# A change to a kernel

A Trainium2 kernel in raw Bass. Each change is traced through the code before it is run; then its result is given, and at the end why.

## The inputs

From the reference program:

~~~python
D_MODEL = 1024
BATCH = 1
SEQ = 256
DEPTH = 2
N_META = 16
D_ATTN = D_MODEL // 2
D_RNN = D_MODEL - D_ATTN
N_HEADS = 8
QK_NOPE = 64
QK_ROPE = 32
QK_HEAD = QK_NOPE + QK_ROPE
V_HEAD = D_ATTN // N_HEADS
Q_LORA = 384
KV_LORA = 256
ROPE_BASE = 10000.0
N_RNN_BLOCKS = 8
RNN_BLOCK = D_RNN // N_RNN_BLOCKS
CONV_W = 4
LRU_C = 8.0
D_FF = 2816
N_EXPERTS = 8
TOP_K = 2
D_FF_EXPERT = 1408
Q_BLOCK = 128
EPS = 1e-6
N_DENSE = (DEPTH + 1) // 2
N_MOE = DEPTH // 2
SPLITS = (Q_LORA, Q_LORA + KV_LORA, Q_LORA + KV_LORA + QK_ROPE, Q_LORA + KV_LORA + QK_ROPE + D_RNN)
D_IN = Q_LORA + KV_LORA + QK_ROPE + 2 * D_RNN
kernel_name = "hymba_mla_rglru_moe_trunk"
~~~

The reference program's inputs, by name, type and shape:

~~~text
x: float32 [1, 256, 1024]
positions: int32 [1, 256]
meta_tokens: float32 [16, 1024]
norm_mix_g: float32 [2, 1024]
w_in: float32 [2, 1024, 1696]
q_norm_g: float32 [2, 384]
w_uq: float32 [2, 384, 768]
kv_norm_g: float32 [2, 256]
w_ukv: float32 [2, 256, 1024]
q_head_g: float32 [2, 96]
k_head_g: float32 [2, 96]
conv_w: float32 [2, 4, 512]
conv_b: float32 [2, 512]
w_a: float32 [2, 8, 64, 64]
b_a: float32 [2, 512]
w_i: float32 [2, 8, 64, 64]
b_i: float32 [2, 512]
lru_lambda: float32 [2, 512]
attn_out_g: float32 [2, 512]
rnn_out_g: float32 [2, 512]
w_out: float32 [2, 1024, 1024]
norm_ffn_g: float32 [2, 1024]
ffn_w_gate: float32 [1, 1024, 2816]
ffn_w_up: float32 [1, 1024, 2816]
ffn_w_down: float32 [1, 2816, 1024]
router_w: float32 [1, 1024, 8]
moe_w_gate: float32 [1, 8, 1024, 1408]
moe_w_up: float32 [1, 8, 1024, 1408]
moe_w_down: float32 [1, 8, 1408, 1024]
~~~

## The kernel

This version passes the check below. Parts that the changes do not touch are left out, as marked.

~~~python
import concourse.bass as bass
from concourse import mybir
from concourse.alu_op_type import AluOpType as ALU
from contextlib import ExitStack, contextmanager
import numpy as np
F32 = mybir.dt.float32
F32R = mybir.dt.float32r
I32 = mybir.dt.int32
U32 = mybir.dt.uint32
ACT = mybir.ActivationFunctionType
AX = mybir.AxisListType
P = 128
D = 1024
KD = D // P
SEQ, NMETA = 256, 16
T = SEQ + NMETA
DEPTH = 2
DH2 = D // 2
CH = DH2 // P
NH, NOPE, ROPE = 8, 64, 32
QKH = NOPE + ROPE
VH = DH2 // NH
QL, KVL = 384, 256
QC, KVC = QL // P, KVL // P
# ... lines 25 to 28 left out
NE, FE = 8, 1408
# ... lines 30 to 32 left out
RAW = 4
# ... lines 34 to 37 left out
HALF_A = 6 * P
HALF_B = FE - HALF_A
# ... lines 40 to 49 left out
C_OWN = C_LATK + 1
# ... lines 51 to 76 left out
ROWS = {}
# ... lines 78 to 84 left out
def columns(inputs):
    c = np.zeros((P, P), np.float32)
    for name, (first, per) in ROWS.items():
        a = inputs["q_head_g" if name == "q_rope_g" else name]
        if name == "q_rope_g":
            c[:, first:first + DEPTH] = np.tile(a[:, NOPE:QKH], (1, P // ROPE)).T
# ... lines 91 to 100 left out
def first_token(l):
    return TILES[tiles(l)[0]][0]
class Block:
    def __init__(self, bank, order, before, per_order=0, per_before=0):
        self.bank, self.order, self.before = bank, order, before
# ... lines 106 to 108 left out
    def emptied(self, i=0):
# ... lines 110 to 112 left out
        self.order, self.before, self.blocks, self.turn = 0, [0] * 8, {}, 0
    def add(self, name, bank=None):
# ... lines 115 to 129 left out
    def link(self, ins):
        ins.then_inc(self.sem, 1)
        self.n += 1
        self.eng.wait_ge(self.sem, self.base + self.n)
# ... lines 134 to 142 left out
PARTS = 4
MIX_SPLIT = 23
# ... lines 145 to 148 left out
W_IN_PIECES = [(0, m * P, P) for m in range(QC)] + [(1, 0, P), (1, P, P), (1, KVL + ROPE - QKH, QKH)]
# ... lines 150 to 163 left out
N_FF = 2 * (FF // GC) + KD
MIX0 = [0, PER_MIX + N_FF]
SPLIT0 = [0, MIX_SPLIT + 2 * N_FF]
# ... lines 167 to 274 left out
def build(nc, ins, out):
# ... lines 276 to 278 left out
    with ExitStack() as ctx:
        def sem(name):
            return ctx.enter_context(nc.semaphore(name))
        def sb(name, shape, dt=F32, to=ctx):
            return to.enter_context(nc.sbuf_tensor(name, shape, dt))
# ... lines 284 to 290 left out
        u32 = sb("u32", [P, KD, T])
# ... lines 292 to 314 left out
        rsb = sb("rsb", [P, T])
# ... lines 316 to 321 left out
        gt = sb("gt", [P, CH, T], to=mixer)
        xc = sb("xc", [P, CH, T], to=mixer)
        ta = sb("ta", [P, CH, T], to=mixer)
# ... lines 325 to 334 left out
        cq = sb("cq", [P, QC, T], to=latent)
# ... lines 336 to 390 left out
        filled = sem("filled")
        emptied = [sem(f"emptied{b}") for b in range(8)]
        x_in = [sem(f"x{n}_in") for n in range(PARTS)]
        first_in = [sem(f"first{n}_in") for n in range(PARTS - 1)]
# ... lines 395 to 411 left out
        squares = sem("squares")
# ... lines 413 to 432 left out
        gsq_done = sem("gsq_done")
        ginner = sem("ginner")
        gtanh = sem("gtanh")
        osq_done = sem("osq_done")
        rnn_done = sem("rnn_done")
# ... lines 438 to 489 left out
        def col(name, l, k=0, rows=slice(0, P)):
            first, per = ROWS[name]
            n = first + l * per + k
            return vec[rows, n:n + 1]
# ... lines 494 to 498 left out
        def bank(b, rows=slice(0, P), cols=slice(0, T)):
            return ps[rows, b.bank, cols]
# ... lines 501 to 552 left out
        def matmul3(pe, dst, w, xs, start, stop, swap=False):
            (wh, wl), (xh, xl) = w, xs
            pe.matmul(dst, wh, xh, start=start, stop=False, skip_group_check=True)
            pe.matmul(dst, wh, xl, start=False, stop=False, skip_group_check=True)
            return pe.matmul(dst, wl, xh, start=False, stop=stop, skip_group_check=True)
# ... lines 558 to 564 left out
        def _(sp):
# ... lines 566 to 570 left out
            def mixer_loads(l):
                pieces = {0: 4, 1: 7, 2: 9, 3: 11, 6: 13, 7: 15, 8: 17, 9: 19, 10: 21, 11: 23}
                for j in range(PER_MIX):
# ... lines 574 to 590 left out
                    if not l and not j:
                        for m in range(PARTS):
                            v = slice(2 * m, 2 * m + 2)
                            if m:
                                sp.dma_start(hT[:, v, :], ins["tokens"][:, v, :]).then_inc(x_in[m], 16)
                            sp.dma_start(slot_of(n, k, c)[:, v, :], src[:, v, :])                              .then_inc(landed[n % RAW] if m == PARTS - 1 else first_in[m], 16)
# ... lines 597 to 601 left out
                    if j == 3:
# ... lines 603 to 606 left out
                        for kind, name in enumerate(("w_a", "w_i")):
                            for s in range(2):
                                r = slice(64 * s, 64 * s + 64)
# ... lines 610 to 634 left out
            def expert_loads(done):
                with sp.Fori(0, NE) as e:
                    for j in range(PER_EXPERT):
                        n = MOE0 + j
                        freed(n, need_lo=MOES0 + 2 * (j - RAW + 1) + EP * (e + done))
                        if j < 8:
                            hf, kind, kk = j // 4, j // 2 % 2, j % 2
                            c0, c = (0, HALF_A) if hf == 0 else (HALF_A, HALF_B)
                            src = eg[kind][bass.ds(e, 1), :, 4 * kk:4 * kk + 4, c0:c0 + c]
# ... lines 644 to 659 left out
        def _(pool):
# ... lines 661 to 673 left out
            r = slice(0, P)
# ... lines 675 to 720 left out
            for l in range(DEPTH):
# ... lines 722 to 727 left out
                own = con[:, C_OWN:C_OWN + NH].rearrange("p (h o) -> p h o", o=1).to_broadcast([P, NH, VH])
                v0 = vt[:, 0, :].rearrange("p (h d) -> p h d", h=NH)
                pool.tensor_tensor(v0, v0, own, ALU.mult).then_inc(v0_done, 1)
# ... lines 731 to 800 left out
        def _(act):
# ... lines 802 to 812 left out
            def split(s, land, src, i=0, chunks=0):
                if land == MIX0[0] and s < PARTS - 1:
# ... lines 815 to 819 left out
                elif s >= SPL:
                    old = [(l, s - SPL - SPLIT0[l]) for l in range(DEPTH) if 0 <= s - SPL - SPLIT0[l] < PARTS - 1]
                    if old:
                        act.wait_ge(part_used, (PARTS - 1) * old[0][0] + old[0][1] + 1)
# ... lines 824 to 826 left out
            def mix(l, *js):
                for j in js:
                    split(SPLIT0[l] + j, *mix_piece(l, j))
            def ff(c, i=0, chunks=0):
                split(FFS0 + c, *ff_piece(c), i, chunks)
            def take(b, dst, func=ACT.Copy, rows=slice(0, P), cols=slice(0, T), done=None, i=0, **kw):
                act.wait_ge(filled, b.ready(i))
                act.activation(dst, bank(b, rows, cols), func, **kw).then_inc(emptied[b.bank], 1)
            def chunk(phase, c, c0, split_it=True):
                act.wait_ge(h_done, KD * phase + c + 1)
                l, g = divmod(phase, 2)
                if split_it:
                    act.activation(uhi[:, c, c0:T], hT[:, c, c0:T], ACT.Copy,
                                   scale=col(("norm_mix_g", "norm_ffn_g")[g], l, c)).then_inc(uhi_done, 1)
                dst = u32 if split_it else qT
                act.activation(dst[:, c, c0:T], hT[:, c, c0:T], ACT.Square).then_inc(nsq_done, 1)
            def root_all(b, dst, n, done):
                act.wait_ge(filled, b.ready())
                act.activation(dst, bank(b), ACT.Sqrt, bias=eps[:, :], scale=1.0 / n).then_inc(emptied[b.bank], 1)
                act.wait_ge(emptied[b.bank], b.before + 1)
                mark().then_inc(done, 1)
            def root_rows(b, rows):
                act.wait_ge(filled, b.ready())
                act.activation(rr[0:rows, :], bank(b, slice(0, rows)), ACT.Sqrt, bias=eps[0:rows, :])\
# ... lines 851 to 853 left out
            def first_high(c):
                act.wait_ge(x_in[c // 2], 16)
                act.activation(uhi[:, c, :], hT[:, c, :], ACT.Copy, scale=col("norm_mix_g", 0, c)).then_inc(uhi_done, 1)
            def first_squares(cs):
                for c in cs:
                    act.activation(u32[:, c, :], hT[:, c, :], ACT.Square).then_inc(nsq_done, 1)
            def tables():
# ... lines 861 to 865 left out
                act.activation(spt[:, 1, :], spt[:, 0, :], ACT.Exp, scale=-1.0).then_inc(splus_e, 1)
# ... lines 867 to 870 left out
            def tokens_high(hf):
                for t in range(2):
                    b = B["ut", t, hf]
                    act.wait_ge(filled, b.ready())
                    v = slice(t * D + hf * 512, t * D + hf * 512 + 512)
                    act.activation(uhi[:, :, :].rearrange("p k t -> p (k t)")[:, v], ps[:, b.bank, :], ACT.Copy)                       .then_inc(tok_hi, 1)
            act.wait_ge(vec_in, 16)
            for m in range(PARTS):
# ... lines 879 to 882 left out
            mix(0, PARTS, PARTS + 1, PARTS + 2)
            for l in range(DEPTH):
                c0 = first_token(l)
                if l:
                    mix(l, 0, 1)
                    chunk(2, KD - 2, 0)
                    chunk(2, KD - 1, 0)
                    mix(l, 2, 3, PARTS, PARTS + 1, PARTS + 2)
                take(B[l, "n1part"], rsb[:, :])
                root_all(B[l, "n1ss"], rsb[:, :], ROPE * D, n1_root)
                for k, (name, c) in enumerate(IN_BLOCKS[:NB - CH]):
                    if (name, c) == ("xr", 2):
# ... lines 895 to 901 stand in the diff
                    if (name, c) == ("xr", 2):
                        if not l:
                            tables()
                        mark(ACT.Tanh)
                def query_ropes():
                    for j in range(2):
                        b = B[l, "qro", j]
                        act.wait_ge(filled, b.ready())
                        act.activation(ksq[:, 4 + j, :], bank(b), ACT.Copy, scale=col("q_rope_g", l))
                        act.activation(u32[:, 4 + j, :], bank(b), ACT.Square).then_inc(emptied[b.bank], 1)
                def pairs(name, dst, sq, js):
                    for j in js:
                        b = B[l, name, j]
                        act.wait_ge(filled, b.ready())
                        for i in range(2):
                            act.activation(dst[0:NOPE, 2 * j + i, :], bank(b, slice(NOPE * i, NOPE * (i + 1))), ACT.Copy)
                        act.activation(sq[:, j, :], bank(b), ACT.Square).then_inc(emptied[b.bank], 1)
                query_ropes()
                pairs("qn", qT, u32, range(2))
                act.wait_ge(hba_done, 1)
                for name, dst, bias in (("wa", ta, hba), ("wi", tb, hbi)):
                    for c in range(CH):
# ... lines 924 to 926 left out
                        act.activation(dst[:, c, :], bank(b), ACT.Tanh, bias=bias[:, n:n + 1], scale=0.5)\
# ... lines 928 to 931 left out
                def decay_exp():
                    for c in range(CH):
                        n = l * CH + c
                        act.activation(xr[:, c, 0:T], ta[:, c, :], ACT.Exp, bias=nsp4[:, n:n + 1], scale=nsp4[:, n:n + 1])
                    mark().then_inc(decay_done, 1)
                    act.wait_ge(decay_done, l + 1)
                def decay_tanh():
                    for c in range(CH):
                        n = l * CH + c
                        act.activation(ta[:, c, :], ta[:, c, :], ACT.Tanh, bias=sp4[:, n:n + 1], scale=sp4[:, n:n + 1])\
                           .then_inc(th_done, 1)
                def value_block(t):
                    take(B[l, "v", t], vt[:, t, :], cols=slice(0, DH2))
                decay_exp()
                pairs("qn", qT, u32, range(2, NH // 2))
# ... lines 947 to 952 left out
                act.activation(ta[:, :, :], ta[:, :, :], ACT.Sqrt, scale=0.25).then_inc(root_done, 1)
                for t in range(3):
                    value_block(t)
                b = B[l, "qrt"]
                act.wait_ge(filled, b.ready())
                for t in range(3):
                    n = TILES[t][1]
                    heads_at = ps[0:n, b.bank, P * t:P * t + P].rearrange("p (g i) -> p g i", i=ROPE)[:, :, 0:2]
                    q = act.activation(rt[0:n, t, :].rearrange("p (g i) -> p g i", i=2), heads_at, ACT.Copy, scale=QKH ** -0.5)
# ... lines 962 to 973 stand in the diff
                def exponential(t, h):
                    lead, n = TILES[t]
                    keys = lead + n
                    act.activation(scores[t][0:n, h, 0:keys], scores[t][0:n, h, 0:keys], ACT.Exp,
                                   bias=small[0:n, t, 1, h:h + 1], accum_out=small[0:n, t, 2, h:h + 1]).then_inc(exp_done, 1)
                def turned(t, h):
# ... lines 980 to 990 left out
                def rn_high(c):
                    act.wait_ge(rnn_done, CH * l + c + 1)
                    act.activation(rnh[:, c, c0:T], xc[:, c, c0:T], ACT.Copy, scale=col("rnn_out_g", l, c)).then_inc(mixhi, 1)
                def exponentials(t, after=None):
# ... lines 995 to 999 left out
                    for h in range(NH):
                        exponential(t, h)
                        if after is not None:
# ... lines 1003 to 1009 left out
                def out_squares(t):
# ... lines 1011 to 1014 left out
                    act.activation(to, osb_of(t), ACT.Square,
# ... lines 1016 to 1023 left out
                b = B[l, "gt", CH - 1]
# ... lines 1025 to 1062 left out
                for t in tl:
                    if t == 2:
                        take(B[l, "rnbc"], rr[:, c0:T], cols=slice(c0, T))
                    out_high(t)
                for m in range(KD):
# ... lines 1068 to 1075 left out
                    chunk(2 * l + 1, m, c0, split_it=l == 0)
                if l == 0:
# ... lines 1078 to 1080 left out
                    act.activation(rsb[:, :], ps[:, 4, 0:T], ACT.Copy).then_inc(n2_part, 1)
                    act.wait_ge(n2_filled, 2)
                    act.activation(rsb[:, :], ps[:, 4, 0:T], ACT.Sqrt, bias=eps[:, :], scale=1.0 / (ROPE * D)).then_inc(n2_root, 1)
                    def tanh_gate(k):
                        act.wait_ge(gs_done, k)
                        act.activation(tff[:, :, :], gsf[:, :, :], ACT.Tanh, scale=0.5).then_inc(sgff, 1)
# ... lines 1087 to 1109 left out
            for hf in range(2):
                for t in range(2):
                    take(B["ht", t, hf], acc[:, t, hf * 512:hf * 512 + 512], cols=slice(0, 512))
            def experts(p):
# ... lines 1114 to 1120 left out
                def result(e, side, early=False):
# ... lines 1122 to 1125 left out
                    act.activation(ysb[:, side, :], ps[:, 4:6, :].rearrange("p b n -> p (b n)"), ACT.Copy,
                                   scale=slotg[:, side, 0:1]).then_inc(y_done, 1)
                def expert(e, half, gathers, more, first=False):
                    n0 = [base[bk] + XB[bk] * e for bk in range(2)]
                    used = W0 + EP * (e + e0)
                    def sigmoid(hf, width):
                        act.wait_ge(w_used, used + 8 * hf + 4)
                        act.wait_ge(slot_done, e + e0 + 1)
                        act.activation(sg[:, 0:2 * width].rearrange("p (b n) -> p b n", b=2), ps[:, 0:2, 0:width],
                                       ACT.Tanh, scale=slotg[:, half, 1:2]).then_inc(sg_done, 1)
# ... lines 1136 to 1141 left out
                    if not first:
                        result(e - 1, 1 - half, early=isinstance(e, int) and e < 3)
# ... lines 1144 to 1150 left out
                    if gathers is not None:
# ... lines 1152 to 1159 left out
                    if gathers is not None:
# ... lines 1161 to 1179 left out
                for hf in range(2):
# ... lines 1181 to 1184 left out
                    v = slice(hf * 512, hf * 512 + 512)
                    act.activation(ysb[:, 1, v], ps[:, 4 + hf, :], ACT.Copy, scale=slotg[:, 1, 0:1])                       .then_inc(y_done if hf else half_done, 1)
# ... lines 1187 to 1195 left out
        def _(dve):
# ... lines 1197 to 1213 left out
            def mix(l, *js):
                for j in js:
                    lo(SPLIT0[l] + j, *mix_piece(l, j))
# ... lines 1217 to 1225 left out
            def low_chunk(phase, c, c0):
                l, g = divmod(phase, 2)
                dve.wait_ge(uhi_done, KD * phase + c + 1)
                dve.scalar_tensor_tensor(ulo[:, c, c0:T], hT[:, c, c0:T], col(("norm_mix_g", "norm_ffn_g")[g], l, c),
                                         uhi[:, c, c0:T].bitcast(F32), ALU.mult, ALU.subtract).then_inc(ulo_done, 1)
            dve.wait_ge(vec_in, 16)
            for m in range(PARTS):
# ... lines 1233 to 1235 left out
            for m in range(PARTS):
                dve.wait_ge(x_in[m], 16)
            dve.engine_nop().then_inc(h_done, KD)
            mix(0, PARTS, PARTS + 1, PARTS + 2)
            for l in range(DEPTH):
                c0 = first_token(l)
                if l:
                    mix(l, 2, 3, PARTS, PARTS + 1, PARTS + 2)
                dve.wait_ge(n1_root, l + 1)
                dve.reciprocal(rsb[:, :], rsb[:, :]).then_inc(rsb_done, 1)
                dve.wait_ge(rsb_done, 2 * l + 1)
                def scaled(name, c):
                    b = B[l, name, c]
                    r = slice(NOPE, QKH) if name == "kr" else slice(0, P)
# ... lines 1250 to 1256 stand in the diff
                    link(dve.tensor_scalar(xc[:, c, :], xr[:, c, 0:T], cw[0], col("conv_b", l, c), ALU.mult, ALU.add))
                    for j in range(1, CONV):
                        q = dve.scalar_tensor_tensor(xc[:, c, :], xr[:, c, j:j + T], cw[j], xc[:, c, :], ALU.mult, ALU.add)
                        if j < CONV - 1:
                            link(q)
                    q.then_inc(xc_done, 1)
                for k, (name, c) in enumerate(IN_BLOCKS[:NB - CH]):
                    if (name, c) == ("xr", 0):
                        link(dve.memset(xr[:, :, 0:CONV - 1], 0.0))
                    scaled(name, c)
                    if name != "xr":
                        dve.engine_nop().then_inc(cq_raw, 1)
                    if (name, c) == ("xr", CH - 1):
                        for bc, lat, g, cs in (("cqbc", cq, "q_norm_g", QC), ("kvbc", ckv, "kv_norm_g", KVC)):
# ... lines 1271 to 1277 stand in the diff
                    if (name, c) == ("xr", 0):
                        convolution(0)
                    if (name, c) == ("xr", 1):
                        rows(l, "lat", 2 * ROPE)
                for c in range(1, CH):
                    convolution(c)
                r = slice(NOPE, QKH)
                dve.tensor_scalar(kr[r, 1, :], kr[r, 0, :], col("k_head_g", l, 0, r), None, ALU.mult).then_inc(krg_done, 1)
                def gelu_gate(c):
                    scaled("gt", c)
# ... lines 1288 to 1291 left out
                link(dve.scalar_tensor_tensor(tb[:, :, :], tb[:, :, :], 1.0, xc[:, :, :], ALU.add, ALU.mult))
# ... lines 1293 to 1305 left out
                for j in range(2):
# ... lines 1307 to 1310 left out
                    for i in range(4):
                        g = slice(ROPE * i, ROPE * (i + 1))
                        q = dve.tensor_tensor(qT[r, 4 * j + i, :], ksq[g, 6 + j, :], ksq[g, 4 + j, :], ALU.add)
                    if j == 0:
                        dve.wait_ge(th_done, CH * (l + 1))
                        dve.scalar_tensor_tensor(ta[:, :, :], square, 1.0, ta[:, :, :], ALU.add, ALU.mult).then_inc(s_done, 1)
# ... lines 1317 to 1319 left out
                dve.tensor_tensor(tb[:, :, :], tb[:, :, :], ta[:, :, :], ALU.mult).then_inc(b_done, 1)
                n = slice(0, NOPE)
                for h in range(0, NH, 2):
# ... lines 1323 to 1328 left out
                    two = slice(b.bank, b.bank + 2)
# ... lines 1330 to 1335 left out
                def scan(*cs):
                    for c in cs:
                        dve.tensor_tensor_scan(xc[:, c, :], decay[:, c, :], tb[:, c, :], 0.0, ALU.mult, ALU.add)
# ... lines 1339 to 1354 left out
                def maxima(t):
# ... lines 1356 to 1360 left out
                    for h in range(NH):
                        b = B[l, "s", t, h]
                        dve.wait_ge(filled, b.ready())
                        q = dve.tensor_tensor_reduce(out=scores[t][0:n, h, 0:keys], in0=ps[0:n, b.bank, 0:keys],
                                                     in1=con[0:n, m0:m0 + keys], scale=rt[0:n, t, h:h + 1],
# ... lines 1366 to 1413 left out
                def rn_low(*cs):
                    for c in cs:
                        dve.wait_ge(mixhi, high["rn"] - CH + c + 1)
                        q = dve.scalar_tensor_tensor(rnl[:, c, c0:T], xc[:, c, c0:T], col("rnn_out_g", l, c),
                                                     rnh[:, c, c0:T].bitcast(F32), ALU.mult, ALU.subtract)
                    if CH - 1 in cs:
                        q.then_inc(rnlo, 1)
                def group_sums():
                    b = B[l, "rnpart"]
                    dve.wait_ge(filled, b.ready())
                    dve.tensor_copy(tb[:, 0, c0:T], bank(b, cols=slice(c0, T))).then_inc(emptied[b.bank], 1)
                def rn_variance():
                    b = B[l, "rnvar"]
                    dve.wait_ge(filled, b.ready())
                    if l == 0:
# ... lines 1429 to 1442 stand in the diff
                gelu_gate(2)
                scan(1, 2, 3)
                gelu_times(0)
                turned(*((1, 0) if l else (0, META)))
                gelu_gate(3)
                if l:
# ... lines 1449 to 1493 left out
                def tokens_low(t, hf):
                    b = B["ut", t, hf]
                    dve.wait_ge(tok_hi, 2 * hf + t + 1)
                    v = slice(t * D + hf * 512, t * D + hf * 512 + 512)
# ... lines 1498 to 1503 left out
                for m in range(KD):
                    b = B[l, "wo", m]
                    dve.wait_ge(filled, b.ready())
                    dve.tensor_tensor(rsb[:, c0:T], bank(b, cols=slice(c0, T)), rr[:, c0:T], ALU.mult)\
                       .then_inc(emptied[b.bank], 1)
                    dve.wait_ge(emptied[b.bank], b.before + 1)
                    dve.tensor_tensor(hT[:, m, c0:T], hT[:, m, c0:T], rsb[:, c0:T], ALU.add).then_inc(h_done, 1)
                    dve.wait_ge(h_done, KD * (2 * l + 1) + m + 1)
                    if l:
                        dve.tensor_scalar(u32[:, m, c0:T], hT[:, m, c0:T], col("norm_ffn_g", l, m), None, ALU.mult)\
# ... lines 1514 to 1523 left out
                    if l == 0:
                        low_chunk(1, m, c0)
                if l == 0:
                    ff(KD - 1 - SPL)
                    dve.wait_ge(n2_root, 1)
                    dve.reciprocal(rsb[:, :], rsb[:, :]).then_inc(rsb_done, 1)
                    def group(banks, k, gate_at, m, lows):
                        dve.wait_ge(filled, gate_at)
                        for q in range(2):
                            dve.tensor_tensor(gsf[:, q, :], ps[:, banks[q], 0:T], rsb[:, :], ALU.mult)\
# ... lines 1534 to 1560 left out
                    for m in range(KD):
# ... lines 1562 to 1564 left out
                        link(dve.tensor_tensor(gsf[:, m % 2, :], bank(b), rsb[:, :], ALU.mult))
# ... lines 1566 to 1571 left out
                        if m == KD - 2:
                            lo(SPLIT0[1], *mix_piece(1, 0))
                            lo(SPLIT0[1] + 1, *mix_piece(1, 1))
                        low_chunk(2, m, 0)
            def hot(i, p):
                for t in range(2):
                    for half in range(2):
                        e = 2 * i + half
                        q = dve.tensor_scalar(onehot[:, t, half, :], con[:, C_IOTA + P * p:C_IOTA + P * p + P],
# ... lines 1581 to 1624 left out
            def shares():
# ... lines 1626 to 1641 left out
                for j in range(2):
                    scale = rtmp[:, 4, 2 * j:2 * j + 2].rearrange("p (t o) -> p t o", o=1).to_broadcast([P, 2, NE])
                    link(dve.tensor_copy(column(3 + 2 * j), scale))
                    dve.tensor_tensor(column(4 + 2 * j), scale, column(3 + 2 * j).bitcast(F32), ALU.subtract)
# ... lines 1646 to 1654 left out
            def experts(p):
# ... lines 1656 to 1671 left out
                def expert(e, half, hot_next, more, first=False):
# ... lines 1673 to 1681 left out
                    def silu(hf, width):
                        dve.wait_ge(sg_done, 2 * (e + e0) + hf + 1)
                        dve.scalar_tensor_tensor(act1[:, 0:2 * width].rearrange(two, b=2), sg[:, 0:2 * width].rearrange(two, b=2),
                                                 1.0, ps[:, 0:2, 0:width], ALU.add, ALU.mult).then_inc(gate_read, 1)
                    def times_up(hf, width):
                        dve.wait_ge(w_used, used + 8 * hf + 8)
                        dve.wait_ge(gate_read, 2 * (e + e0) + hf + 2)
                        cols = slice(HALF_A * hf, HALF_A * hf + 2 * width)
                        dve.scalar_tensor_tensor(hact[:, cols].rearrange(two, b=2), act1[:, 0:2 * width].rearrange(two, b=2),
                                                 slotg[:, half, 2:3], ps[:, 2:4, 0:width], ALU.mult, ALU.mult)                           .then_inc(hact_done, 1)
                    if first and not p:
                        shares()
                    w(e, p, 3, 4)
                    slots(e, half, n0[0] + 1)
# ... lines 1696 to 1700 left out
                    if hot_next is not None:
# ... lines 1702 to 1738 left out
        def _(pe):
# ... lines 1740 to 1746 left out
            def total_by_groups(bk, src):
                for c in range(KD):
                    g = c % 4
                    q = pe.matmul(ps[ROPE * g:ROPE * (g + 1), bk, 0:T], ones(slice(0, P), ROPE), src[:, c, :],
                                  start=(c < 4), stop=(c >= 4), skip_group_check=True)
                return q
            def total(bk):
                return pe.matmul(ps[:, bk, 0:T], ones(slice(0, P), P), rsb[:, :], start=True, stop=True)
            def spread(bk, row, width=P):
                return pe.matmul(ps[0:width, bk, 0:T], ident[:, row:row + 1].to_broadcast([P, width]), rr[:, :],
# ... lines 1757 to 1759 left out
            def dense_block(b, s, ks, n, c0, x_of, row0=0, start=True, stop=True):
                chunk_ready(s)
                for kk in ks:
                    at = (kk - row0) * n
                    w = (whi[:, s % SPL, at:at + n], wlo[:, s % SPL, at:at + n])
                    q = matmul3(pe, ps[0:n, b.bank, c0:T], w, x_of(kk, slice(c0, T)), start and kk == ks[0], stop and kk == ks[-1])
                return q
            def normed_in(kk, cols):
                return uhi[:, kk, cols], ulo[:, kk, cols]
            def dense_in(kk, cols):
                return ahi[:, kk, cols], alo[:, kk, cols]
            for _ in range(WARM):
                pe.matmul(ps[:, 7, 0:T], rr[:, 0:P], rr[:, :], start=True, stop=True)
            for l in range(DEPTH):
                c0 = first_token(l)
                def query_latents():
                    for part in range(PARTS):
                        s = SPLIT0[l] + part
                        chunk_ready(s)
                        for c in range(QC):
                            b = B[l, "q", c]
                            if part == 0:
                                fill(pe, b)
                            for k in range(2):
                                kk = 2 * part + k
                                if c == 0:
# ... lines 1786 to 1792 stand in the diff
                            q.then_inc(part_used, 1)
                def w_in_block(k):
# ... lines 1795 to 1801 stand in the diff
                        w_in_block(k)
                    if k == QC - 1:
                        b = B[l, "n1part"]
                        fill(pe, b)
                        pe.wait_ge(nsq_done, 2 * KD * l + KD)
                        total_by_groups(b.bank, u32).then_inc(filled, 1)
                    if k == QC:
# ... lines 1809 to 1811 left out
                    if (name, c) == ("xr", 1):
                        b = B[l, "latss"]
                        fill(pe, b)
                        pe.wait_ge(squares, (2 + CH) * l + 2)
                        pe.wait_ge(con_in, 16)
                        for c in range(QC + KVC):
                            k, second = divmod(c, 2)
                            n, at = (KVC, C_LATK) if second else (QC, C_LATQ)
                            q = pe.matmul(ps[ROPE * second:ROPE * (second + 1), b.bank, 0:T], con[:, at:at + ROPE],
                                          u32[:, QC * second + k, :], start=(k == 0), stop=(k == n - 1), skip_group_check=True)
                        q.then_inc(filled, 1)
                    if (name, c) == ("xr", CH - 1):
                        pe.wait_ge(rows_done, ROWS_DONE[l, "lat"])
                        for row, bc in enumerate(("cqbc", "kvbc")):
                            b = B[l, bc]
                            fill(pe, b)
                            spread(b.bank, ROPE * row).then_inc(filled, 1)
                def gate_half(c, half):
                    k = NB - CH + c
                    b = B[l, "gt", c]
# ... lines 1832 to 1838 stand in the diff
                n = MIX0[l] + UQ
                wq = raw[:, n % RAW, 0:QC * NH * QKH].rearrange("p (k c) -> p k c", k=QC)
                pe.wait_ge(landed[n % RAW], 16 * (n // RAW + 1))
                pe.wait_ge(lat_done, 5 * l + 3)
                def query_block(b, heads, at, width):
                    fill(pe, b)
# ... lines 1845 to 1851 stand in the diff
                    for j in js:
                        query_block(B[l, "qn", j], (2 * j, 2 * j + 1), 0, NOPE)
                for j in range(2):
                    query_block(B[l, "qro", j], range(4 * j, 4 * j + 4), NOPE, ROPE)
                query_pairs(range(2))
                pe.wait_ge(gdiag_in, 64 * (l + 1))
                for kind, name in enumerate(("wa", "wi")):
                    for c in range(CH):
# ... lines 1860 to 1862 left out
                        pe.matmul(bank(b), gdiag[:, kind, c, :], xc[:, c, :], start=True, stop=True).then_inc(filled, 1)
                query_pairs(range(2, NH // 2))
                r = slice(NOPE, QKH)
# ... lines 1866 to 1878 left out
                def key_pairs(js):
                    for j in js:
                        b = B[l, "kn", j]
                        fill(pe, b)
                        for k in range(KVC):
                            for i in range(2):
                                at = (2 * j + i) * (NOPE + VH)
                                q = pe.matmul(bank(b, slice(NOPE * i, NOPE * (i + 1))), wkv[:, k, at:at + NOPE], ckv[:, k, :],
# ... lines 1887 to 1906 left out
                for part in (0, 1, 3, 2):
                    if part == 2:
                        pe.wait_ge(ksq_done, l + 1)
                    for g in range(NH // 2):
                        w, sq = ((con[:, C_PAIR + 2:C_PAIR + 2 + ROPE], u32[:, g, :]),
                                 (con[:, C_QR + g % 2 * 4:C_QR + g % 2 * 4 + ROPE], u32[:, 4 + g // 2, :]),
# ... lines 1913 to 1955 left out
                def squares_by_groups():
                    b = B[l, "rnpart"]
                    fill(pe, b)
                    pe.wait_ge(squares, (2 + CH) * (l + 1))
                    for c in range(CH):
                        q = pe.matmul(ps[ROPE * c:ROPE * (c + 1), b.bank, c0:T], ones(slice(0, P), ROPE), ta[:, c, c0:T],
# ... lines 1962 to 2017 left out
                for what, t in ATTENTION[l]:
                    if what == "scores":
                        score(t)
                    elif what == "gt" and t < 3:
                        gate_half(t, 1)
                    elif what == "gt":
# ... lines 2024 to 2038 left out
                def chosen(c):
# ... lines 2040 to 2051 left out
                    for t in range(2):
# ... lines 2053 to 2056 left out
                        q = pe.transpose(ps[:, b.bank, c % 4 * P:c % 4 * P + P], u32[:, c, lead:lead + n], ident)
# ... lines 2058 to 2060 left out
                for m in halves:
                    b = B[l, "wo", m]
                    fill(pe, b)
                    dense_block(b, SPLIT0[l] + N_IN + m, range(CH, KD), P, c0, mix_in, stop=False)
# ... lines 2065 to 2072 left out
                for m in range(KD):
# ... lines 2074 to 2076 left out
                    dense_block(b, SPLIT0[l] + N_IN + m, range(CH) if m in halves else range(KD), P, c0, mix_in,
# ... lines 2078 to 2082 left out
                else:
                    def group(banks, s, per, i, emp):
# ... lines 2085 to 2087 left out
                        for m, ks in steps:
                            if ks[0] == 0:
                                chunk_ready(s + m, i, per)
                                pe.wait_ge(emptied[banks[m]], emp[m])
                            for kk in ks:
                                if m == 0 and not per:
                                    pe.wait_ge(ulo_done, KD + kk + 1)
                                sl = (s + m) % SPL
                                at = kk * P
                                q = matmul3(pe, ps[:, banks[m], 0:T], (whi[:, sl, at:at + P], wlo[:, sl, at:at + P]),
                                            (uhi[:, kk, :], ulo[:, kk, :]), kk == 0, kk == KD - 1)
                            if ks[-1] < KD - 1:
                                continue
                            q.then_inc(filled, 1)
                            if not per and m == 0:
                                pe.wait_ge(emptied[4], B["ff", 0].before)
                                pe.wait_ge(nsq_done, 2 * KD)
                                total_by_groups(4, u32).then_inc(n2_filled, 1)
# ... lines 2106 to 2113 left out
                    def down(m, hf):
                        b = B["dn", m % 4]
                        k0 = hf * FC // 2
                        return dense_block(b, FFS0 + 44 + 2 * m + hf, range(k0, k0 + FC // 2), P, 0, dense_in, row0=k0,
# ... lines 2118 to 2172 left out
            def experts(p):
# ... lines 2174 to 2191 left out
                def expert(e, half, pair, gathers, first=False):
# ... lines 2193 to 2196 left out
                    def hidden(hf, kind, width, js):
                        for c in js:
# ... lines 2199 to 2203 left out
                            for k in range(2):
                                kk = 2 * c + k
# ... lines 2206 to 2222 left out
                    def down(*js):
                        for j in js:
                            sl = weights(j)
                            c, n = divmod(in_turn(e, j) - 16, 2)
                            for k in range(2 if c == 3 else 3):
                                kk = 3 * c + k
# ... lines 2229 to 2313 left out
~~~

## The check

Each version is built for the chip and then run in the instruction-level simulator with its race detector on. The run must end, and the outputs must be finite and agree with the reference within bounds. A version can fail by a data race, a semaphore race, a deadlock, NaN or inf, wrong values, a read of memory that it has not written, or a refusal by the build. The simulator fills memory that was never written with NaN and refuses most reads of bytes that still belong to an earlier tile. The race detector takes semaphore waits and drains, with what follows from them, as order. Queue order serves between TensorE's matmuls and transposes, except in the row-tile case below; on another engine it does not order a compute instruction's write after an earlier compute instruction's read, whatever the distance. It also counts as data races, when nothing orders them, two engines on one PSUM bank and 32-partition quadrant, reads included; two matmuls from different row tiles of one tiling mode into one bank and quadrant; and two Pool instructions in which different Q7 cores both read or both write the same 16 partitions, the cores being counted from each operand's start partition. A wait on an engine's compute instruction covers its earlier compute instructions. Most reads of SBUF or PSUM bytes last written under another tensor's name are refused, padding included.

## Change 1, to the kernel above

~~~diff
--- before.py
+++ after.py
@@ -895,7 +895,8 @@
                         root_rows(B[l, "latss"], 2 * ROPE)
                     if name == "xr" and c == 0:
                         act.wait_ge(cq_raw, 6 * l + 6)
-                        act.activation(u32[:, 0:QC, :], cq[:, :, :], ACT.Square).then_inc(squares, 1)
+                        own = slice(first_token(l), T)
+                        act.activation(u32[:, 0:QC, own], cq[:, :, own], ACT.Square).then_inc(squares, 1)
                         act.activation(u32[:, QC:QC + KVC, :], ckv[:, :, :], ACT.Square).then_inc(squares, 1)
                         act.activation(kr[NOPE:QKH, 2, :], kr[NOPE:QKH, 0, :], ACT.Square).then_inc(krsq_done, 1)
                     mix(l, *later(k))
@@ -962,12 +963,13 @@
                 q.then_inc(emptied[b.bank], 1)
                 mark().then_inc(qscale_done, 1)
                 mark(ACT.Exp)
+                own = slice(first_token(l), T)
                 def gate_square(c):
                     act.wait_ge(gt_done, CH * l + c + 1)
-                    act.activation(ta[:, c, :], gt[:, c, :], ACT.Square).then_inc(gsq_done, 1)
+                    act.activation(ta[:, c, own], gt[:, c, own], ACT.Square).then_inc(gsq_done, 1)
                 def gate_tanh(c):
                     act.wait_ge(ginner, CH * l + c + 1)
-                    act.activation(ta[:, c, :], ta[:, c, :], ACT.Tanh, scale=0.7978845608028654 * 0.044715).then_inc(gtanh, 1)
+                    act.activation(ta[:, c, own], ta[:, c, own], ACT.Tanh, scale=0.7978845608028654 * 0.044715).then_inc(gtanh, 1)
                 def rnn_square(c):
                     act.wait_ge(rnn_done, CH * l + c + 1)
                     act.activation(ta[:, c, :], xc[:, c, :], ACT.Square).then_inc(squares, 1)
@@ -1250,7 +1252,13 @@
                     dst = {"q": cq[:, c % QC, :], "kv": ckv[:, c % KVC, :], "kr": kr[r, 0, :], "xr": xr[:, c, CONV - 1:],
                            "gt": gt[:, c, :]}[name]
                     dve.wait_ge(filled, b.ready())
-                    dve.tensor_tensor(dst, bank(b, r), rsb[r, :], ALU.mult).then_inc(emptied[b.bank], 1)
+                    read = bank(b, r)
+                    own = slice(first_token(l), T)
+                    if name in ("q", "gt"):
+                        dst, read = dst[:, own], read[:, own]
+                    else:
+                        own = slice(0, T)
+                    dve.tensor_tensor(dst, read, rsb[r, own], ALU.mult).then_inc(emptied[b.bank], 1)
                     dve.wait_ge(emptied[b.bank], b.before + 1)
                 def convolution(c):
                     cw = [vec[:, ROWS["conv_w"][0] + (l * CONV + j) * CH + c:][:, 0:1] for j in range(CONV)]
@@ -1271,7 +1279,8 @@
                             b = B[l, bc]
                             dve.wait_ge(filled, b.ready())
                             for m in range(cs):
-                                dve.scalar_tensor_tensor(lat[:, m, :], lat[:, m, :], col(g, l, m), bank(b), ALU.mult,
+                                own = slice(first_token(l) if lat is cq else 0, T)
+                                dve.scalar_tensor_tensor(lat[:, m, own], lat[:, m, own], col(g, l, m), bank(b)[:, own], ALU.mult,
                                                          ALU.mult).then_inc(lat_done, 1)
                             dve.engine_nop().then_inc(emptied[b.bank], 1)
                     mix(l, *later(k))
@@ -1429,14 +1438,15 @@
                         dve.tensor_scalar(rnv[0:NMETA, 0:1], ps[0:NMETA, b.bank, 0:1], 1.0 / (ROPE * DH2), EPS, ALU.mult, ALU.add)
                     dve.tensor_scalar(rnv[:, 1:3], ps[:, b.bank, 1:3], 1.0 / (ROPE * DH2), EPS, ALU.mult, ALU.add)\
                        .then_inc(emptied[b.bank], 1)
+                own = slice(first_token(l), T)
                 def gelu_inner(c):
                     dve.wait_ge(gsq_done, CH * l + c + 1)
-                    dve.scalar_tensor_tensor(ta[:, c, :], ta[:, c, :], 1 / 0.044715, gt[:, c, :], ALU.add, ALU.mult)\
+                    dve.scalar_tensor_tensor(ta[:, c, own], ta[:, c, own], 1 / 0.044715, gt[:, c, own], ALU.add, ALU.mult)\
                        .then_inc(ginner, 1)
                 def gelu_times(c):
                     dve.wait_ge(gtanh, CH * l + c + 1)
-                    link(dve.scalar_tensor_tensor(ta[:, c, :], ta[:, c, :], 1.0, gt[:, c, :], ALU.add, ALU.mult))
-                    dve.scalar_tensor_tensor(xc[:, c, :], ta[:, c, :], 0.5, xc[:, c, :], ALU.mult, ALU.mult).then_inc(rnn_done, 1)
+                    link(dve.scalar_tensor_tensor(ta[:, c, own], ta[:, c, own], 1.0, gt[:, c, own], ALU.add, ALU.mult))
+                    dve.scalar_tensor_tensor(xc[:, c, own], ta[:, c, own], 0.5, xc[:, c, own], ALU.mult, ALU.mult).then_inc(rnn_done, 1)
                 for t in tiles(l):
                     maxima(t)
                 gelu_inner(0)
@@ -1786,7 +1796,7 @@
                                     pe.wait_ge(ulo_done, 2 * KD * l + kk + 1)
                                 at = k * QL + c * P
                                 w = (whi[:, s % SPL, at:at + P], wlo[:, s % SPL, at:at + P])
-                                q = matmul3(pe, bank(b), w, normed_in(kk, slice(0, T)), kk == 0, kk == KD - 1)
+                                q = matmul3(pe, bank(b)[:, c0:T], w, normed_in(kk, slice(c0, T)), kk == 0, kk == KD - 1)
                             if part == PARTS - 1:
                                 q.then_inc(filled, 1)
                         if part < PARTS - 1:
@@ -1795,7 +1805,8 @@
                     name, c = IN_BLOCKS[k]
                     b = B[l, name, c]
                     fill(pe, b)
-                    dense_block(b, SPLIT0[l] + PARTS - QC + k, range(KD), W_IN_PIECES[k][2], 0, normed_in).then_inc(filled, 1)
+                    first = c0 if name in ("q", "gt") else 0
+                    dense_block(b, SPLIT0[l] + PARTS - QC + k, range(KD), W_IN_PIECES[k][2], first, normed_in).then_inc(filled, 1)
                 query_latents()
                 for k, (name, c) in enumerate(IN_BLOCKS[:NB - CH]):
                     if k >= QC:
@@ -1832,7 +1843,7 @@
                     ks = range(half * KD // 2, (half + 1) * KD // 2)
                     if half == 0:
                         fill(pe, b)
-                    q = dense_block(b, SPLIT0[l] + PARTS - QC + k, ks, W_IN_PIECES[k][2], 0, normed_in, start=half == 0, stop=half == 1)
+                    q = dense_block(b, SPLIT0[l] + PARTS - QC + k, ks, W_IN_PIECES[k][2], c0, normed_in, start=half == 0, stop=half == 1)
                     if half:
                         q.then_inc(filled, 1)
                 w_in_block(NB - CH)
@@ -1845,7 +1856,7 @@
                     for k in range(QC):
                         for i, h in enumerate(heads):
                             c = h * QKH + at
-                            q = pe.matmul(bank(b, slice(width * i, width * (i + 1))), wq[:, k, c:c + width], cq[:, k, :],
+                            q = pe.matmul(bank(b, slice(width * i, width * (i + 1)), slice(c0, T)), wq[:, k, c:c + width], cq[:, k, c0:],
                                           start=(k == 0), stop=(k == QC - 1), skip_group_check=True)
                     q.then_inc(filled, 1)
                 def query_pairs(js):
~~~

### Trace

**Step 1. The hunks.**
- H1 (ACT): the Square of `cq` into `u32[:, 0:QC]` is cut to `own = first_token(l):T`; semaphore `squares`.
- H2 (ACT): `gate_square` and `gate_tanh` are cut to `own` on `ta`, `gt`; `gsq_done`, `gtanh`.
- H3 (DVE `scaled`): for "q" and "gt", `dst`, the bank read and `rsb` are cut to `own`; `emptied[b.bank]`.
- H4 (DVE): the norm scaling of `cq` is cut to `own`, `ckv` stays full; `lat_done`.
- H5 (DVE): `gelu_inner` and `gelu_times` are cut to `own` on `ta`, `gt`, `xc`; `ginner`, `rnn_done`.
- H6 (PE `query_latents`): banks `B[l, "q", c]` are written at `c0:T`.
- H7 (PE `w_in_block`): `first = c0` for "q" and "gt".
- H8 (PE `gate_half`): "gt" banks are written at `c0:T`.
- H9 (PE `query_block`): "qn" and "qro" banks are written at `c0:T` from `cq[:, k, c0:]`.

**Step 2. The value of `c0`.** T = 256 + 16 = 272. `TILES` and `tiles` are left out. The printed `rn_variance` handles `rnv[0:NMETA, 0:1]` only `if l == 0`, and `turned(*((1, 0) if l else (0, META)))` starts layer 1 at tile 1. These point to `c0` = 0 in layer 0 and 16 in layer 1. Layer 0 then keeps 0:272 everywhere and is unchanged. Layer 1 uses 16:272, 256 columns, and columns 0:16 are left stale.

**Step 3. Semaphores.** No instruction, increment or wait is added or removed. `squares` still gains 2 + CH = 6 per layer, and the wait `(2 + CH) * l + 2` is 2, then 8. `lat_done` gains 3 + 2 = 5 per layer, matching `5 * l + 3` = 3, then 8. Every access is a subset of an earlier access at the same place in the stream, so no new pair of accesses arises.

**Step 4. The name `own`.** Does it shadow a name or change under a closure?
- On ACT, H1 sets it inside the k loop and H2 sets it again before the gate functions; both equal `first_token(l):T`.
- In `scaled` it is assigned locally, so the `slice(0, T)` branch does not leak out.
- H4 leaves `own` = 0:272 after the `ckv` trips (m = 0, 1), but H5 assigns it again just before `gelu_inner` is defined.
- The `own` in `_(pool)` belongs to another function.

No printed line between these assignments and the calls rebinds it; parts of both engine bodies are left out.

**Step 5. Shapes and operands in layer 1.**
- H3, "q": `dst[:, own]`, `read[:, own]`, `rsb[r, own]` are all [128, 256]. For "xr", `xr[:, c, CONV - 1:]`, the bank and `rsb[r, 0:T]` stay 272 wide.
- H4: `lat[:, m, own]` and `bank(b)[:, own]` are [128, 256], with one PSUM tensor input.
- H6: output and both moving operands are 256 wide. H7 and H8 go through `ps[0:n, b.bank, c0:T]` and `x_of(kk, slice(c0, T))`, the form "wo" already takes with `c0`.
- H9: `bank(b, rows, slice(c0, T))` is [width, 256]; `cq` has free size T, so `cq[:, k, c0:]` is 256 wide.

The offset is 16 × 4 = 64 bytes, a multiple of the element size, and the outputs end at byte 1088 of a 2 KiB bank.

**Step 6. Accumulation bits.** The Trainium skill, "PSUM — Partial Sum Buffer", states that a first matmul clears the written bits of the whole bank on the quadrants it writes, and leaves the data. In H6, `kk == 0` starts each bank and kk = 1…7 add onto 16:272. In H9, k = 0 starts each head on its own rows: 0:32 … 96:128 for "qro", 0:64 and 64:128 for "qn". These are separate quadrants. All matmuls of a group share the same columns, so the sums on 16:272 are whole.

**Step 7. "q" and "gt" banks.** Does anything read their columns 0:16? The printed reader is `scaled`, which H3 cuts to `own` for exactly these two names. `gt[:, c, 0:16]` is read by `gate_square`, `gelu_inner` and `gelu_times`, all cut. The rest of `gelu_gate` (1288 to 1291) and the use of `B[l, "gt", CH - 1]` after line 1024 are left out.

**Step 8. `u32[:, 0:3, 0:16]`.** The "latss" matmul reads `u32[:, QC * second + k, :]` in full. Who wrote 0:16 in layer 1? `chunk(2, KD - 2, 0)` passes `c0` = 0 and writes `u32[:, c, 0:T]`, and `total_by_groups(b.bank, u32)` reads all eight chunks at 0:T after `nsq_done` ≥ 24. The bytes therefore hold finite squares of `hT` under the name `u32`, written earlier by ACT. A matmul keeps columns apart, and the query sum (rows 0:32) is apart from the key sum (rows 32:64). `Sqrt` of a non-negative sum plus `eps` is finite. `spread` contracts over all partitions of `rr` with a one-hot column, and zero times a finite value leaves "kvbc" right. "cqbc" is wrong only at 0:16, which H4 skips.

**Step 9. "qn" and "qro" banks.** `query_ropes` and `pairs` still read `bank(b)` at 0:272, while H9 writes 16:272. Are columns 0:16 unwritten? Banks are views of the single `ps`. Layer 0 fills many blocks at 0:272 on 128 rows ("q", "kv", "xr", "qn", "qro", "wa"), so stale fp32 data is expected. The bank assignment is left out, so whether each such bank had all 128 rows filled cannot be confirmed from the printed lines. The stale values would be earlier matmul results, finite, and their squares stay in fp32 range. Order is unchanged: ACT reads after `wait_ge(filled, b.ready())`, and PE's earlier writes precede that increment.

**Step 10. Where the stale query columns go.** They reach `qT[:, h, 0:16]`, `ksq[:, 4 + j, 0:16]` and `u32[:, 0:6, 0:16]`. The `qT` add works column by column. The "qkss" matmuls take `u32[:, g, :]`, one column per token; `for t in range(3)` copies all tiles into `rt`, so `rt[0:16, 0, :]` belongs to meta queries. `maxima` runs over `tiles(l)`, which skips tile 0 in layer 1, so that scale is unused. The steps between the squares and "qrt" are partly left out; squares are non-negative, so a root there gives no NaN. Keys and values come from `ckv` and `kr`, which stay full.

**Step 11. `ta` and `xc`.** `scan` still covers 0:272, so the recurrence includes the meta tokens. After H5, `xc[:, c, 0:16]` holds the ungated scan output, finite. `rnn_square` squares it in full into `ta`, but `squares_by_groups` reads `ta[:, c, c0:T]`, and `rn_high`, `rn_low` and `group_sums` all use `c0:T`. Does `rnn_square` overwrite `ta[:, c, 0:16]` unordered against DVE's earlier full read in `tb * ta`? It waits on `rnn_done`, raised by a later DVE instruction, which covers that read.

**Step 12. Weighing.** No fault follows from the printed lines. Counts are unchanged, accesses shrink, and the stale columns 0:16 reach no consumer of layer 1's kept tokens. The riskiest access is ACT's full read of the "qn" and "qro" banks over columns H9 no longer writes. It is ordered by `act.wait_ge(filled, b.ready())`, its bytes should come from earlier full fills, and `for t in tiles(l)` keeps the result out of the scores. The remaining risks are an unfilled bank corner or a non-finite intermediate in left-out lines. The forecast is a pass.

Verdict before the run: it passes the check (chance of passing: 82 in 100).

### Result

The version passed the check. It also gave the right result on a Trainium2 chip.

## Why change 1 passed

A near version read memory that it had not written, or went out of bounds:

~~~text
RuntimeError: Attempt to read data for sbuf tensor cq (id: 50) accessed memory that's potentially conflicting with
  - pT (line 283, 
~~~

From that version to this one (the hunks that bear on the fault; 2 others are left out):

~~~diff
--- before.py
+++ after.py
@@ -896,5 +896,6 @@
                     if name == "xr" and c == 0:
                         act.wait_ge(cq_raw, 6 * l + 6)
-                        act.activation(u32[:, 0:QC, :], cq[:, :, :], ACT.Square).then_inc(squares, 1)
+                        own = slice(first_token(l), T)
+                        act.activation(u32[:, 0:QC, own], cq[:, :, own], ACT.Square).then_inc(squares, 1)
                         act.activation(u32[:, QC:QC + KVC, :], ckv[:, :, :], ACT.Square).then_inc(squares, 1)
                         act.activation(kr[NOPE:QKH, 2, :], kr[NOPE:QKH, 0, :], ACT.Square).then_inc(krsq_done, 1)
@@ -1278,5 +1280,6 @@
                             dve.wait_ge(filled, b.ready())
                             for m in range(cs):
-                                dve.scalar_tensor_tensor(lat[:, m, :], lat[:, m, :], col(g, l, m), bank(b), ALU.mult,
+                                own = slice(first_token(l) if lat is cq else 0, T)
+                                dve.scalar_tensor_tensor(lat[:, m, own], lat[:, m, own], col(g, l, m), bank(b)[:, own], ALU.mult,
                                                          ALU.mult).then_inc(lat_done, 1)
                             dve.engine_nop().then_inc(emptied[b.bank], 1)
@@ -1853,5 +1857,5 @@
                         for i, h in enumerate(heads):
                             c = h * QKH + at
-                            q = pe.matmul(bank(b, slice(width * i, width * (i + 1))), wq[:, k, c:c + width], cq[:, k, :],
+                            q = pe.matmul(bank(b, slice(width * i, width * (i + 1)), slice(c0, T)), wq[:, k, c:c + width], cq[:, k, c0:],
                                           start=(k == 0), stop=(k == QC - 1), skip_group_check=True)
                     q.then_inc(filled, 1)
~~~

The weak place is `cq[:, :, 0:16]` in layer 1. `scaled` now writes `cq` only at `own = slice(first_token(l), T)`, likely 16:272 (`TILES` is left out). The near version had that narrowed write but kept three full-width readers of `cq`: the Square of `cq[:, :, :]`, the norm scaling of `lat[:, m, :]`, and `cq[:, k, :]` in `query_block`. Its message, a read of `cq` "potentially conflicting with" `pT`, shows that `cq` shares bytes with `pT`. The skipped columns were likely last written as `pT` in layer 0. The message does not name the reader; the Square is likely, since the norm scaling follows from it through `squares` and "latss".

The deciding rule is the check's: most reads of bytes last written under another tensor's name are refused. The original kernel was protected by the full-width write in `scaled`. This version is protected by `cq[:, :, own]`, `lat[:, m, own]` and `cq[:, k, c0:]`, which read only what `scaled` wrote.

The full reads that remain are of a different kind. `u32[:, 0:3, 0:16]` holds the norm squares that `total_by_groups` already reads in full. The "qn" and "qro" banks stay under the single name `ps`. What the near version would give on a chip is not run; the right result of this version on the chip comes from its own chip run.

The trace in hindsight. Steps 5, 8 and 9 decided it: they matched the widths of the narrowed operands and looked for a prior writer behind the full reads of `u32` and of the "qn" and "qro" banks, which Step 9 could only presume for the banks. The gap is that no step asked who last wrote `cq[:, :, 0:16]`; `to=latent` hinted at reuse, and the sharing with `pT` was missed. Step 12 therefore ranked the PSUM read as riskiest, while the near version broke on `cq`. Steps 2, 4, 7, 9 and 10 rested on left-out lines, and Step 2's 16 is an inference. The result settles Step 7's unseen `gt` lines, Step 9's unfilled bank corner and Step 10's non-finite doubt for these inputs.

To carry over. When a change narrows the columns written into an SBUF tensor allocated in a shorter-lived scope, list every reader of that tensor and confirm that each is narrowed alike or that the bytes it still reads were last written under that tensor's name. The skipped bytes may last have been written under another tensor's name, and the check refuses most such reads even where the value is never used.
